# A change to a kernel

A Trainium2 kernel in raw Bass. Each change is traced through the code before it is run; then its result is given, and at the end why.

## The inputs

From the reference program:

~~~python
D_MODEL = 1024
BATCH = 1
SEQ = 1024
DEPTH = 1
HEAD_DIM = 64
D_A = D_MODEL // 4
D_B = 3 * D_MODEL // 8
D_C = 3 * D_MODEL // 8
D_MIX = D_A + D_B + D_C
N_HEADS_A = D_A // HEAD_DIM
N_BLOCKS_B = D_B // HEAD_DIM
N_HEADS_C = D_C // HEAD_DIM
CHUNK = 128
CONV_B = 4
LRU_C = 8.0
LORA_W = 64
LORA_A = 64
LORA_G = 128
D_FF = 2816
CONV_FF = 3
N_MOD = 6
EPS = 1e-6
LN_EPS = 1e-5
GN_EPS = 64e-5
P_A = 2 * D_A
P_B = 2 * D_B
P_C = 3 * D_C + LORA_W + LORA_A + LORA_G
P_IN = P_A + P_B + P_C
_first_inputs = first_inputs
_narrow_inputs = first_inputs
CHUNK_2 = 64
D_MIX_2 = D_MODEL
S5_WIDTH = D_MIX_2 // 2
S5_GROUP = 16
S5_GROUPS = S5_WIDTH // S5_GROUP
S5_STATE = 64
S5_DT_MIN = 0.001
S5_DT_MAX = 0.1
RET_WIDTH = D_MIX_2 - S5_WIDTH
RET_HEADS = 4
RET_DV = RET_WIDTH // RET_HEADS
RET_DK = RET_DV // 2
D_IN = S5_WIDTH + 2 * RET_HEADS * RET_DK + 2 * RET_WIDTH
CONV_W = 3
ROPE_BASE = 10000.0
DEEPNORM_ALPHA = (2.0 * DEPTH) ** 0.25
DEEPNORM_BETA = (8.0 * DEPTH) ** -0.25
def setup_inputs(seed=0):
    out = dict(first_inputs(seed))
    for name, value in second_inputs(seed + 1).items():
        if name != "x":
            out[name + "_2"] = value
    return out
def setup_inputs(seed=0):
    import zlib
    import numpy as np
    out = dict(_drawn_inputs(seed))
    spreads = {}
    factors = {'rwkv_k_k': 2.694, 's5_lambda_re_2': 3.237, 's5_glu_b_2': 8.0, 's5_out_gain_2': 4.303}
    for name, (base, spread) in spreads.items():
        noise = np.random.default_rng([zlib.crc32(name.encode()), seed]).standard_normal(out[name].shape)
        drawn = base * np.exp(spread * noise) if base else spread * noise
        out[name] = __import__('jax').numpy.asarray(drawn.astype(out[name].dtype))
    for name, factor in factors.items():
        out[name] = (out[name] * factor).astype(out[name].dtype)
    return out
~~~

## The kernel

This version passes the check below. Parts that the changes do not touch are left out, as marked.

~~~python
from contextlib import ExitStack
import numpy as np
import concourse.bass as bass
from concourse import mybir
F32 = mybir.dt.float32
BF16 = mybir.dt.bfloat16
F32R = mybir.dt.float32r
I32 = mybir.dt.int32
ALU = mybir.AluOpType
ACT = mybir.ActivationFunctionType
P = 128
D = 1024
S = 1024
# ... lines 14 to 17 left out
EPS = 1e-6
LN_EPS = 1e-5
# ... lines 20 to 40 left out
NVEC = _at
# ... lines 42 to 49 left out
NCONST = _at
# ... lines 51 to 54 left out
        at, n = CONST[name]
# ... lines 56 to 84 left out
    half = 32
# ... lines 86 to 91 left out
def build(nc, a):
    with ExitStack() as ctx:
        sems, counts = {}, {}
        def E(name):
            if name not in sems:
                sems[name] = ctx.enter_context(nc.semaphore(name))
            return sems[name]
        def sb(name, shape, dt=F32):
            return ctx.enter_context(nc.sbuf_tensor(name, shape, dt))
        with nc.sbuf_tensor("work", [P, 47, S], F32) as W:
# ... lines 102 to 109 left out
        par = sb("par", [P, NVEC])
        cst = sb("cst", [P, NCONST])
        sm = sb("small", [P, 320])
# ... lines 113 to 119 left out
        def w(slot):
            if slot >= 48:
                return EX[:, slot - 48, :]
            return W[:, slot, :] if slot < 47 else slot_47[:, :]
        def col(name, i=0, n=1):
            return par[:, COL[name] + i:COL[name] + i + n]
        def const(name):
            at, n = CONST[name]
            return cst[:, at:at + n]
        def small(at, n=1):
            return sm[:, at:at + n]
        def bank(b):
            return PT[b // 2][:, (b % 2) * 512:(b % 2) * 512 + 512]
        MOD, G1, G2, OMM, CLRU, NCLRU, OMKA, EPSC, PMID, PEND, STAT = 0, 48, 56, 64, 76, 80, 84, 88, 92, 116, 140
        RS, KKS, GNS = 220, 232, 248
        X, H = 0, 8
        U, V, T, XR, G, LRU2 = 16, 0, 2, 5, 18, 32
        RR, KK, VV, XWA, XG = 21, 24, 27, 30, 31
        Z, B, GG, BV = 0, 3, (6, 7, 32), (33, 34, 37)
        T1, T2, T3, T4 = 47, 48, 49, 50
        CB, MODRING = 33, 21
        WRAW, HLO = 35, 38
        CA, CB_, CC, CD = (8, 9, 10), (11, 12, 13), (14, 15, 38), (39, 40, 41)
# ... lines 143 to 146 left out
        plan, place, ordinal = [], {}, {}
        n_by = {"act": 0, "dve": 0}
        def use(name, eng):
            n_by[eng] += 1
            place[name] = len(plan)
            ordinal[name] = n_by[eng]
# ... lines 153 to 164 stand in the diff
            use(f"c{j}", "dve")
        BESIDE = (("c1", "c4", "c7"), ("c2", "c5", "c8"), ("o0", "o1", "o2"))
        for i in range(3):
            first, second, third = BESIDE[i]
# ... lines 169 to 184 left out
        for nm in ("ss2", "rb2", "ssf", "rbf"):
# ... lines 186 to 199 left out
        NJOBS2 = len(JOBS2)
        job2 = {nm: n for n, (nm, _) in enumerate(JOBS2)}
        for item in ORDER2:
# ... lines 203 to 209 left out
            else:
                for nm, eng in S5_STEPS[item[0]]:
                    use(f"{nm}{item[1]}", eng)
        for nm, eng in [("sc0", "dve"), ("kt0", "act"), ("sc1", "dve"), ("kt1", "act"), ("sc2", "dve"), ("sc3", "dve"),
# ... lines 214 to 228 stand in the diff
            counts[name] = counts.get(name, 0) + 1
            ins.then_inc(E(name), 1)
            eng.wait_ge(E(name), counts[name])
            return counts[name]
        def filled(eng, name):
            eng.wait_ge(E("pt_filled"), place[name] + 1)
        def emptied(eng, ins, name, who):
            did(eng, ins, f"pt_emptied_{who}")
        def claim(pe, name):
            at = place[name] - 4
# ... lines 239 to 245 stand in the diff
        def p1_raw(n):
            return M27[:, WRAW - 27 + n % 2, :]
        def p1_hi(n):
            return WR[:, n % 3, :]
        def p1_lo(n):
            return M45[:, :, :].rearrange("p a n -> p (a n)").bitcast(BF16)[:, (n % 3) * S:(n % 3) * S + S]
        def hi(slot):
            return HR[:, slot - H, :]
        def top_half(ap):
            return ap.bitcast(BF16)[:, 1::2]
        def lo(slot, i):
            return w(slot + i // 2).bitcast(BF16)[:, (i % 2) * S:(i % 2) * S + S]
        def token_sums(pe, name, src, rhs, n):
            claim(pe, name)
# ... lines 260 to 265 stand in the diff
            pe.wait_ge(E(ready[0]), ready[1])
            for st in range(8):
                ins = pe.matmul(pt(name)[:, st * P:(st + 1) * P], rows(st), const("ident"), start=True, stop=True,
                                skip_group_check=True)
            ins.then_inc(E("pt_filled"), 1)
        def one_row(st):
            return small(RS + st).to_broadcast([P, P])
        def head_rows(pe, name, ready, at):
            claim(pe, name)
            pe.wait_ge(E(ready[0]), ready[1])
            for st in range(8):
                for h in range(2):
                    ins = pe.matmul(pt(name)[h * HD:(h + 1) * HD, st * P:(st + 1) * P],
                                    small(at + 2 * st + h).to_broadcast([P, HD]), const("ident"), start=True, stop=True,
                                    skip_group_check=True)
# ... lines 281 to 284 left out
        def stats_matmuls(pe, name, src, n, weights, ready, per=1):
# ... lines 286 to 294 left out
        def linear(pe, name, weights, rhs_slots, wait=None, ready=None):
# ... lines 296 to 380 left out
            def V_(ins, name="dve_step"):
                return did(dve, ins, name)
# ... lines 383 to 588 left out
        def rstd_act(act, n):
            act.wait_ge(E("rstd_recip"), n)
            did(act, act.activation(small(RS, 8), small(RS, 8), ACT.Sqrt), "rstd_sqrt")
        def rstd_dve(dve, name, scale, eps):
            filled(dve, name)
            did(dve, dve.tensor_scalar(small(RS, 8), pt(name)[:, 0:8], scale, eps, ALU.mult, ALU.add), "pt_emptied_dve")
            did(dve, dve.reciprocal(small(RS, 8), small(RS, 8)), "rstd_recip")
# ... lines 596 to 611 left out
        def after_core_dve(dve):
            def V_(ins, name="dve_step"):
                return did(dve, ins, name)
# ... lines 615 to 617 left out
                V_(dve.tensor_tensor(w(Z + i), w(Z + i), pt(f"gm{i}")[:, :], ALU.subtract), "pt_emptied_dve")
# ... lines 619 to 642 left out
            for k in range(9):
# ... lines 644 to 646 left out
                if k > 0:
                    dve.wait_ge(E("rhs_hi"), 8 + k)
                    V_(dve.scalar_tensor_tensor(lo(HLO, k - 1), w(SQ2[k - 1]), small(MOD + 24 + k - 1),
                                                hi(H + k - 1).bitcast(F32),
                                                ALU.add, ALU.subtract), "rhs_split")
# ... lines 652 to 669 stand in the diff
            return HR[:, k, :] if t == 0 else HR0[:, k, :]
# ... lines 671 to 674 left out
        FH = FT // 2
        WCOLS = FH * P
# ... lines 677 to 679 left out
        def w_hi(n, cols):
            return WR[:, :, :].rearrange("p a n -> p (a n)")[:, (n % 2) * WCOLS:(n % 2) * WCOLS + cols]
        def w_lo(n, cols):
            flat = M45[:, :, :].rearrange("p a n -> p (a n)").bitcast(BF16)
            return flat[:, (n % 2) * WCOLS:(n % 2) * WCOLS + cols]
        def hidden_lo(j):
            return M27[:, j // 2, :].bitcast(BF16)[:, (j % 2) * S:(j % 2) * S + S]
        JOBS = 2 * (2 * FH + 8)
# ... lines 688 to 717 left out
        def ffn_pt(t, n):
            return PT[(FFN_PT[t] + n) % 4]
        def pt_released(at):
            t, half, i = at // JOBS, at % JOBS // (JOBS // 2), at % (JOBS // 2)
            if i < 2 * FH:
                return E("ffn_product" if i % 2 else "ffn_conv"), FT * t + FH * half + i // 2 + 1
            return E("ffn_added"), 16 * t + 8 * half + i - 2 * FH + 1
        def ffn_pe(pe, t):
# ... lines 726 to 749 stand in the diff
                        else:
# ... lines 751 to 760 stand in the diff
                    at = JOBS * t + n
                    pe.wait_ge(E("ffn_w_split"), at + 1)
                    pe.wait_ge(*pt_released(at - 4))
                    for ks in (range(FH - 1), (FH - 1,)):
                        for h in range(2):
                            seq = slice(h * 512, h * 512 + 512)
                            early = m == 0 and h == 0
                            ins = passes(ffn_pt(t, n)[:, seq], n, WCOLS, ks, lambda k: HH[:, k, seq],
                                         lambda k: hidden_lo(k)[:, seq], ks[0] == 0, ks[0] > 0,
                                         (lambda k: pe.wait_ge(E("ffn_hidden"), FT * t + FH * half + k + 1))
# ... lines 771 to 823 left out
        COS_, SIN_, BR, BRS, CLS, TMP = 32, 33, 34, 37, 6, 47
# ... lines 825 to 828 left out
        CL = flat28[:, 0:1152].rearrange("p (g j c) -> p g j c", g=8, j=9)
# ... lines 830 to 843 left out
        KZ, SCS, STB, QX = (28, 29, 30, 31), (32, 33, 37, 34), (5, 6), (22, 23)
        TS, YS, YSLO, YRLO = (38, 39, 40, 41), (16, 17, 18, 19), 38, 28
        RVS = GNS
# ... lines 847 to 869 left out
        def mixer2_sp(sp):
            def load(n):
                if n < NJOBS2:
                    if n < 2:
                        sp.wait_ge(E("ffn_w_split"), JOBS)
                    else:
                        sp.wait_ge(E("w_split"), NJOBS1 + n - 1)
                    sp.dma_start(p2_raw(n), p2_src(n)).then_inc(E(f"w_in{n % 2}"), 16)
# ... lines 878 to 881 left out
            sp.wait_ge(E("ffn_w_used"), JOBS)
            sp.dma_start(w(SCOEF)[:, 512:640], a["s5_cols"]).then_inc(E("s5_in"), 16)
            sp.dma_start(NROW, a["n_row"]).then_inc(E("s5_in"), 16)
            for k in range(8):
                if k < 7:
                    sp.wait_ge(E("x2"), k + 1)
# ... lines 888 to 900 stand in the diff
                        sp.wait_ge(E("pt_emptied_act"), ordinal[f"b2u{q}"])
# ... lines 902 to 911 left out
            sp.dma_start(W[:, GLUW:GLUW + 2, :], a["w_glu"]).then_inc(E("glu_in"), 16)
            filled(sp, "b2g3")
# ... lines 914 to 920 stand in the diff
            ffn_sp(sp, 1, a["w_up_2"], a["w_down_2"])
            for k in range(8):
                sp.wait_ge(E("x4_ready"), k + 1)
                sp.dma_start(a["out"][:, k, :], w(H + k)).then_inc(E("out"), 16)
            sp.wait_ge(E("out"), 128)
        def mixer2_pool(pool):
            def G_(ins, name="pool_step"):
                return did(pool, ins, name)
            def split_lo(n):
                if n < NJOBS2:
                    pool.wait_ge(E("w_hi"), NJOBS1 + n + 1)
                    G_(pool.tensor_tensor(p1_lo(n), p2_raw(n), p1_hi(n).bitcast(F32), ALU.subtract), "w_split")
# ... lines 933 to 953 left out
            def outputs(q):
                if q > 0:
                    pool.wait_ge(E("pt_filled"), place[f"yy{q - 1}"] + 1)
                dst = CL[:, :, 1:9, :]
# ... lines 958 to 961 left out
                dst = view(CLS)
                G_(pool.tensor_tensor(dst, bc(C2, q), pw(PWR, q, False, 1), ALU.mult))
                G_(pool.tensor_tensor(view(TMP), bc(C1, q), pw(PWI, q, False, 1), ALU.mult))
# ... lines 965 to 981 stand in the diff
                elif it[0] == "B" and it[1] < 3:
# ... lines 983 to 989 stand in the diff
                return pe.matmul(o, l, r, start=start, stop=stop, skip_group_check=True)
            def three(o, whi, wlo, xhi, xlo, first, last):
# ... lines 992 to 996 left out
            def proj2(it):
# ... lines 998 to 1000 left out
                for h in range(2):
                    seq = slice(h * 512, h * 512 + 512)
# ... lines 1003 to 1009 left out
                ins.then_inc(E("pt_filled"), 1)
            def first_pair():
                for n in range(2):
# ... lines 1013 to 1019 stand in the diff
                            ins = three(pt(f"b2u{n}")[:, seq], *weights(n, k), hi(H + k)[:, seq], lo(HLO, k)[:, seq],
                                        k == 0, k == 7)
                        if k == 7:
                            ins.then_inc(E("pt_filled"), 1)
            def values(r):
                for v in (2 * r, 2 * r + 1):
                    claim(pe, f"b2v{v}")
                for kp in range(4):
                    n = job2[f"V{r}k{kp}"]
                    pe.wait_ge(E("w_split"), NJOBS1 + n + 1)
                    for s in range(4):
                        tok = slice((4 * r + s) * P, (4 * r + s + 1) * P)
# ... lines 1032 to 1163 left out
            pe.wait_ge(E("pt_emptied_act"), ordinal["roB1"])
            for h in range(4):
                stats_matmuls(pe, f"rm{h}", SCS[h], 1, const("ones"), None)
            ones = const("ones")[:, 0:1]
# ... lines 1168 to 1181 stand in the diff
                    n = job2[f"p{part}{m // 2}"]
                    claim(pe, f"p{m}{part}")
                    if m % 2 == 0:
                        pe.wait_ge(E("w_split"), NJOBS1 + n + 1)
                    for h in range(2):
                        seq = slice(h * 512, h * 512 + 512)
# ... lines 1188 to 1197 left out
                    ins.then_inc(E("pt_filled"), 1)
            out_part("a", lambda k: HR0[:, k, :], lambda k: lo(YSLO, k), "y_s5_split")
            out_part("b", lambda k: HR0[:, 4 + k, :], lambda k: lo(YRLO, k), "y_ret_split")
            for t, sq, base in ((1, range(26, 34), 24), (2, range(0, 8), 32)):
# ... lines 1202 to 1214 stand in the diff
        def mixer2_act(act):
            def A_(dst, src, func, name, **kw):
                return did(act, act.activation(dst, src, func, **kw), name)
            TWO_PI = 6.283185
            ys = a["y_scratch"].rearrange("(g c) (s n) -> s c g n", c=16, s=8)
            def split_hi(n):
                if n < NJOBS2:
                    act.wait_ge(E(f"w_in{n % 2}"), 16 * ((NJOBS1 + 9 - n % 2) // 2 + n // 2 + 1))
                    A_(p1_hi(n), p2_raw(n), ACT.Copy, "w_hi")
            act.wait_ge(E("ffn_w_used"), JOBS)
# ... lines 1225 to 1309 left out
            for h in range(4):
                act.wait_ge(E("pt_emptied_dve"), ordinal[f"rm{h}"])
                A_(w(KZ[h]), w(SCS[h]), ACT.Square, "ret_squares")
# ... lines 1313 to 1325 stand in the diff
                else:
                    act.wait_ge(E("pt_emptied_dve"), ordinal["rs5"])
# ... lines 1328 to 1334 left out
            for t, sq in ((1, range(26, 34)), (2, range(0, 8))):
                for k in range(8):
                    if k < 7:
                        act.wait_ge(E("centered"), 7 * (t - 1) + k + 1)
# ... lines 1339 to 1344 stand in the diff
                        act.wait_ge(E("ln_scaled"), 7 * (t - 1) + k + 1)
                    else:
                        act.wait_ge(E("pt_emptied_dve"), ordinal[f"rl{t}"])
# ... lines 1348 to 1352 left out
        def mixer2_dve(dve):
            def V_(ins, name="dve_step"):
                return did(dve, ins, name)
# ... lines 1356 to 1409 left out
            def tables(q):
# ... lines 1411 to 1419 left out
                V_(dve.tensor_scalar(t, w(SIN_), 0.25, None, ALU.add))
                V_(dve.tensor_scalar(w(GS), t, RND, RND, ALU.add, ALU.subtract))
                V_(dve.tensor_tensor(t, t, w(GS), ALU.subtract), "s5_table_args")
            dve.wait_ge(E("x2_out"), 128)
            tables(0)
            for it in ORDER2:
                if isinstance(it, str):
                    continue
# ... lines 1428 to 1436 left out
                    V_(dve.tensor_tensor(s, s, p, ALU.add), "pt_emptied_dve")
# ... lines 1438 to 1443 left out
                    V_(dve.tensor_tensor(w(TP), w(TP), pt(f"tp{q}")[:, :], ALU.add), "pt_emptied_dve")
# ... lines 1445 to 1449 left out
                    V_(dve.tensor_tensor(w(GS), pt(f"xx{q}")[:, :], w(COS_), ALU.mult), "pt_emptied_dve")
                    filled(dve, f"xs{q}")
                    V_(dve.tensor_tensor(w(BRS), pt(f"xs{q}")[:, :], w(SIN_), ALU.mult), "pt_emptied_dve")
# ... lines 1453 to 1501 left out
            dve.wait_ge(E("pt_emptied_act"), ordinal["glu3"])
# ... lines 1503 to 1507 left out
            def variance(h):
                filled(dve, f"rv{h}")
# ... lines 1510 to 1520 stand in the diff
                    V_(dve.scalar_tensor_tensor(w(YS[m]).rearrange("p (n s) -> p s n", s=8),
# ... lines 1522 to 1537 left out
            for m in range(8):
                filled(dve, f"p{m}a")
                dve.wait_ge(E(f"x_in{3 * (m // 4)}"), 32 if m >= 4 else 48)
                V_(dve.scalar_tensor_tensor(w(H + m), w(H + m), ALPHA, pt(f"p{m}a")[:, :], ALU.mult, ALU.add), "pt_emptied_dve")
            for m in range(8):
                filled(dve, f"p{m}b")
                V_(dve.tensor_tensor(w(H + m), w(H + m), pt(f"p{m}b")[:, :], ALU.add), "pt_emptied_dve")
                add_x(dve, 0, m)
            for t in (1, 2):
                filled(dve, f"lm{t}")
# ... lines 1548 to 1554 stand in the diff
                                                ALU.mult), "ln_scaled" if k < 7 else "pt_emptied_dve")
# ... lines 1556 to 1562 left out
                    ffn_dve(dve, 1, "ffn_conv_w_2", None, ALPHA)
# ... lines 1564 to 1580 stand in the diff
                    sp.wait_ge(E("mod_head"), 16)
# ... lines 1582 to 1584 left out
                sp.dma_start(W[:, at:at + 4, :], a["w_mod"][:, 16 + 4 * g:20 + 4 * g, :])                    .then_inc(E(f"mod_tail_in{g % 2}"), 16)
# ... lines 1586 to 1605 left out
        def _(pool):
            for n in range(NJOBS1):
                pool.wait_ge(E("w_hi"), n + 1)
                did(pool, pool.tensor_tensor(p1_lo(n), p1_raw(n), p1_hi(n).bitcast(F32), ALU.subtract), "w_split")
            core_pool(pool)
            pool.wait_ge(E("pt_emptied_dve"), ordinal["f4"])
            ffn_pool(pool, 0)
            mixer2_pool(pool)
            pool.wait_ge(E("pt_filled"), place["p7b"] + 1)
            ffn_pool(pool, 1)
# ... lines 1616 to 1628 stand in the diff
                if 0 in halves:
                    claim(pe, name)
                    pe.wait_ge(E("w_split"), n + 1)
# ... lines 1632 to 1639 stand in the diff
                        pe.matmul(out, top_half(p1_hi(n))[:, k * P:k * P + P], lo(HLO, k)[:, seq], start=False, stop=False,
                                  skip_group_check=True)
                    for k in range(8):
                        ins = pe.matmul(out, p1_lo(n)[:, k * P:k * P + P], top_half(hi(H + k)[:, seq]), start=False,
# ... lines 1644 to 1687 stand in the diff
            for j in (9, 10, 0, 3, 6):
# ... lines 1689 to 1702 left out
            for i in range(3):
                first, second, third = BESIDE[i]
# ... lines 1705 to 1717 left out
            after_core_pe(pe)
# ... lines 1719 to 1758 stand in the diff
            for i in range(3):
                filled(act, f"xr{i}")
# ... lines 1761 to 1833 left out
        def _(dve):
# ... lines 1835 to 1859 stand in the diff
            V_(dve.tensor_tensor(small(CLRU, 3), small(NCLRU, 3), col("lru_lambda", 0, 3), ALU.max), "lam_abs")
# ... lines 1861 to 1895 left out
                V_(dve.tensor_tensor(vv, vv, w(T + 1)[:, at:at + 256].unsqueeze(1).to_broadcast([P, 8, 256]), op), "v_normed")
# ... lines 1897 to 1908 left out
                    V_(dve.tensor_tensor(w(U + i)[rows], w(U + i)[rows], w(T + 2)[rows], ALU.mult), "dve_step")
# ... lines 1910 to 1925 left out
            V_(dve.tensor_tensor(small(MOD + 16, 32), small(MOD + 16, 32), col("b_mod", 16, 32), ALU.add), "dve_step")
# ... lines 1927 to 1960 left out
                V_(dve.tensor_scalar(small(KKS, 16), pt(f"kks{i}")[:, 0:16], 1e-24, None, ALU.max), "pt_emptied_dve")
                V_(dve.reciprocal(small(KKS, 16), small(KKS, 16)), "kk_recip")
                filled(dve, f"kkb{i}")
                V_(dve.tensor_tensor(kk, kk, pt(f"kkb{i}")[:, :], ALU.mult), "pt_emptied_dve")
# ... lines 1965 to 1978 left out
                V_(dve.tensor_tensor(w(BV[i]), pt(f"bon{i}")[:, :], v, ALU.mult), "pt_emptied_dve")
# ... lines 1980 to 1991 left out
    cols = np.concatenate([rows(g["s5_lambda_re_2"][0]), rows(g["s5_lambda_im_2"][0]), spread(g["s5_log_step_2"][0]),
                           np.tile(g["s5_d_2"][0].reshape(S5_G, 16).T, (8, 1))], 1)
    bc = np.concatenate([stack(bre, bim), stack(bim, bre), stack(cre, cim), stack(cim, cre)], 1).reshape(P, 2, 1024)
    w_in = g["w_in_2"][0]
# ... lines 1996 to 2027 left out
    w_in = g["w_in"][0]
# ... lines 2029 to 2031 left out
        "w_in": tiles(w_in), "w_v": w_in[:, 256:512].reshape(8, P, 256).transpose(1, 0, 2).reshape(P, 2, 1024),
# ... lines 2033 to 2052 left out
~~~

## The check

Each version is built for the chip and then run in the instruction-level simulator with its race detector on. The run must end, and the outputs must be finite and agree with the reference within bounds. A version can fail by a data race, a semaphore race, a deadlock, NaN or inf, wrong values, a read of memory that it has not written, or a refusal by the build. The simulator fills memory that was never written with NaN and refuses most reads of bytes that still belong to an earlier tile.

## Change 1, to the kernel above

~~~diff
--- before.py
+++ after.py
@@ -153,12 +153,14 @@
             plan.append((name, eng))
         def pt(name):
             return PT[place[name] % 4]
-        for nm, eng in [("ss1", "dve"), ("rb1", "dve"), ("uA0", "act"), ("vA0", "act"), ("vA1", "act"), ("uA1", "act"),
-                        ("xr0", "dve"), ("xr1", "dve"), ("xr2", "dve"),
-                        ("mx00", "dve"), ("mx01", "dve"), ("mx10", "dve"), ("mx11", "dve")]:
+        for nm, eng in [("ss1", "act"), ("cs1", "dve"), ("rb1", "dve"), ("uA0", "act"), ("uA1", "act"), ("vA0", "act"),
+                        ("vA1", "act"), ("xr0", "dve"), ("xr1", "dve"), ("xr2", "dve")]:
             use(nm, eng)
         for i in range(3):
             use(f"yg{i}", "act")
+            if i == 0:
+                for nm in ("mx00", "mx01", "mx10", "mx11"):
+                    use(nm, "dve")
             use(f"ra{i}", "act")
             use(f"ix{i}", "act")
         for j in (9, 10, 0, 3, 6):
@@ -214,15 +216,16 @@
                         ("glu0", "act"), ("glu1", "act"), ("glu2", "act"), ("glu3", "act"),
                         ("roA0", "act"), ("roA1", "act"), ("kv0", "dve"), ("kv1", "dve"), ("roB0", "act"), ("roB1", "act"),
                         ("rm0", "dve"), ("rm1", "dve"), ("rm2", "dve"), ("rm3", "dve"), ("rv0", "dve"), ("rv1", "dve"),
-                        ("ss5", "dve"), ("rv2", "dve"), ("rv3", "dve"), ("rs5", "dve"),
-                        ("rr0", "dve"), ("rr1", "dve"), ("rr2", "dve"), ("rr3", "dve")]:
+                        ("rv2", "dve"), ("rv3", "dve"), ("ss5", "dve"), ("rr0", "dve"), ("rr1", "dve"), ("rs5", "dve"),
+                        ("rr2", "dve"), ("rr3", "dve")]:
             use(nm, eng)
         for part in "ab":
             for m in range(8):
                 use(f"p{m}{part}", "dve")
         for t in (1, 2):
             use(f"lm{t}", "dve")
-            use(f"lv{t}", "dve")
+            use(f"lv{t}", "act")
+            use(f"lc{t}", "dve")
             use(f"rl{t}", "dve")
         FFN_PT = [place[nm] + 1 for nm in ("rb2", "rl1")]
         def did(eng, ins, name):
@@ -239,7 +242,7 @@
             if at >= 0:
                 other, who = plan[at]
                 pe.wait_ge(E(f"pt_emptied_{who}"), ordinal[other])
-        JOBS1 = [("uA0", 0), ("vA1", None), ("vA1", None), ("uA1", 1)] + [(f"xr{i}", 4 + i) for i in range(3)] + [
+        JOBS1 = [("uA0", 0), ("uA1", 1), ("vA1", None), ("vA1", None)] + [(f"xr{i}", 4 + i) for i in range(3)] + [
             (f"yg{i}", 7 + i) for i in range(3)] + [(f"c{j}", 10 + j) for j in (9, 10, 0, 3, 6, 1, 4, 7, 2, 5, 8)]
         NJOBS1 = len(JOBS1)
         job1 = {nm: n for n, (nm, _) in enumerate(JOBS1)}
@@ -260,6 +263,25 @@
             for st in range(8):
                 ins = pe.matmul(pt(name)[:, n * st:n * st + n], src[:, st * P:(st + 1) * P], rhs, start=True, stop=True,
                                 skip_group_check=True)
+            ins.then_inc(E("pt_filled"), 1)
+        ROW = 47
+        def row_sums(pe, name, src, counts):
+            claim(pe, name)
+            for k, s in enumerate(src):
+                pe.wait_ge(E("squares"), counts[k])
+                for h in range(2):
+                    ins = pe.matmul(pt(name)[0:1, h * 512:h * 512 + 512], const("ones")[:, 0:1],
+                                    w(s)[:, h * 512:h * 512 + 512], start=(k == 0), stop=(k == 7), skip_group_check=True)
+            ins.then_inc(E("pt_filled"), 1)
+        def row_kept(act, name):
+            filled(act, name)
+            emptied(act, act.activation(w(ROW)[0:1, :], pt(name)[0:1, :], ACT.Copy), name, "act")
+        def row_columns(pe, name, row):
+            claim(pe, name)
+            pe.wait_ge(E("pt_emptied_act"), ordinal[row])
+            for st in range(8):
+                ins = pe.matmul(pt(name)[:, st:st + 1], w(ROW)[0:1, st * P:(st + 1) * P], const("ones")[0:1, 0:1],
+                                start=True, stop=True, skip_group_check=True)
             ins.then_inc(E("pt_filled"), 1)
         def token_rows(pe, name, ready, rows):
             claim(pe, name)
@@ -652,18 +674,13 @@
             ffn_dve(dve, 0, "ffn_conv_w", lambda m: small(MOD + 40 + m), None)
             rstd_dve(dve, "ssf", 1.0 / D, EPS)
             filled(dve, "rbf")
-            for k in range(9):
-                if k < 8:
-                    V_(dve.scalar_tensor_tensor(w(X + k), w(X + k), col("norm_final", k), pt("rbf")[:, :], ALU.mult, ALU.mult),
-                       "x2" if k < 7 else "pt_emptied_dve")
-                if k > 0:
-                    dve.wait_ge(E("rhs_hi"), 16 + k)
-                    V_(dve.tensor_tensor(lo(HLO, k - 1), w(X + k - 1), hi(H + k - 1).bitcast(F32), ALU.subtract), "rhs_split")
+            for k in range(8):
+                V_(dve.scalar_tensor_tensor(w(X + k), w(X + k), col("norm_final", k), pt("rbf")[:, :], ALU.mult, ALU.mult),
+                   "x2" if k < 7 else "pt_emptied_dve")
         def add_square(dve, squares, base, k):
             if k >= 1:
                 dve.wait_ge(E("squares"), base + k + 1)
                 did(dve, dve.tensor_tensor(w(squares[0]), w(squares[0]), w(squares[k]), ALU.add), "square_sums")
-        X_ORDER = (0, 1, 4, 5, 2, 3, 6, 7)
         XSUM = (23, 38)
         XB = (X, H)
         def x_hi(t, k):
@@ -726,24 +743,42 @@
             def claim_first(n):
                 other, who = plan[FFN_PT[t] - 4 + n]
                 pe.wait_ge(E(f"pt_emptied_{who}"), ordinal[other])
-            def passes(out, n, cols, ks, x_hi, x_lo, first, last, wait=None):
+            def passes(out, n, cols, ks, rhs_hi, rhs_lo, first, last, wait=None):
                 for k in ks:
                     if wait:
                         wait(k)
-                    pe.matmul(out, w_hi(n, cols)[:, k * P:k * P + P], x_hi(k), start=first and k == ks[0], stop=False,
+                    pe.matmul(out, w_hi(n, cols)[:, k * P:k * P + P], rhs_hi(k), start=first and k == ks[0], stop=False,
                               skip_group_check=True)
                 for k in ks:
-                    pe.matmul(out, top_half(w_hi(n, cols))[:, k * P:k * P + P], x_lo(k), start=False, stop=False,
+                    pe.matmul(out, top_half(w_hi(n, cols))[:, k * P:k * P + P], rhs_lo(k), start=False, stop=False,
                               skip_group_check=True)
                 for k in ks:
-                    ins = pe.matmul(out, w_lo(n, cols)[:, k * P:k * P + P], top_half(x_hi(k)), start=False,
+                    ins = pe.matmul(out, w_lo(n, cols)[:, k * P:k * P + P], top_half(rhs_hi(k)), start=False,
                                     stop=last and k == ks[-1], skip_group_check=True)
                 return ins
+            def first_pair(t):
+                for n in range(2):
+                    pe.wait_ge(E("ffn_w_split"), JOBS * t + n + 1)
+                    claim_first(n)
+                for k in range(8):
+                    pe.wait_ge(E("rhs_split"), 8 + 8 * t + k + 1)
+                    for n in range(2):
+                        for h in range(2):
+                            seq = slice(h * 512, h * 512 + 512)
+                            ins = passes(ffn_pt(t, n)[:, seq], n, D, (k,), lambda k: x_hi(t, k)[:, seq],
+                                         lambda k: lo(HLO, k)[:, seq], k == 0, k == 7)
+                        if k == 7:
+                            ins.then_inc(E("ffn_w_used"), 1)
             n = 0
             for half in range(2):
                 for j in range(FH):
                     for g in range(2):
                         at = JOBS * t + n
+                        if half == 0 and j == 0:
+                            if g == 0:
+                                first_pair(t)
+                            n += 1
+                            continue
                         pe.wait_ge(E("ffn_w_split"), at + 1)
                         if n >= 4:
                             pe.wait_ge(*pt_released(at - 4))
@@ -751,10 +786,8 @@
                             claim_first(n)
                         for h in range(2):
                             seq = slice(h * 512, h * 512 + 512)
-                            early = half == 0 and j == 0 and g == 0 and h == 0
                             ins = passes(ffn_pt(t, n)[:, seq], n, D, range(8), lambda k: x_hi(t, k)[:, seq],
-                                         lambda k: lo(HLO, k)[:, seq], True, True,
-                                         (lambda k: pe.wait_ge(E("rhs_split"), 8 + 16 * t + k + 1)) if early else None)
+                                         lambda k: lo(HLO, k)[:, seq], True, True)
                         ins.then_inc(E("ffn_w_used"), 1)
                         n += 1
                 for m in range(8):
@@ -888,13 +921,14 @@
                 else:
                     sp.wait_ge(E("pt_emptied_dve"), ordinal["rbf"])
                 sp.dma_start(a["x2_scratch"][:, k, :], w(X + k)).then_inc(E("x2_out"), 16)
+            load(2)
             for it in ORDER2:
                 if isinstance(it, str):
                     for n in jobs_of(it):
-                        load(n + 2)
+                        load(n + 3)
                 if it == "u0":
                     sp.wait_ge(E("x2_out"), 128)
-                    sp.wait_ge(E("rhs_split"), 16 + 8)
+                    sp.wait_ge(E("x2_split"), 8)
                     sp.dma_start(w(RETC)[:, 0:768], a["ret"]).then_inc(E("ret_in"), 16)
                 if it == "q0":
                     for q in range(4):
@@ -914,7 +948,7 @@
             for h in range(2):
                 sp.dma_start(W[:, H + 4 * h:H + 4 * h + 4, :], a["x2_scratch"][:, 4 * h:4 * h + 4, :])\
                     .then_inc(E(f"x_in{3 * h}"), 16)
-            for n in range(job2["pa2"], NJOBS2):
+            for n in range(job2["pa3"], NJOBS2):
                 load(n)
             sp.wait_ge(E("y_ret_split"), 4)
             sp.wait_ge(E("w_split"), NJOBS1 + NJOBS2)
@@ -965,17 +999,21 @@
                 G_(pool.tensor_tensor(dst, dst, view(TMP), ALU.subtract), "cls_ready")
             split_lo(0)
             split_lo(1)
+            for k in range(8):
+                pool.wait_ge(E("rhs_hi"), 16 + k + 1)
+                G_(pool.tensor_tensor(lo(HLO, k), w(X + k), hi(H + k).bitcast(F32), ALU.subtract), "x2_split")
             pool.wait_ge(E("ffn_w_used"), JOBS)
             G_(pool.memset(BPAD, 0.0))
+            split_lo(2)
             pool.wait_ge(E("x2_out"), 128)
-            pool.wait_ge(E("rhs_split"), 16 + 8)
+            pool.wait_ge(E("x2_split"), 8)
             G_(pool.memset(w(P1), 0.0), "s5_zeroed")
             G_(pool.memset(w(P2), 0.0), "s5_zeroed")
             for it in ORDER2:
                 if isinstance(it, str):
                     for n in jobs_of(it):
-                        split_lo(n + 2)
-                    if it == "u3":
+                        split_lo(n + 3)
+                    if it == "u2":
                         pool.wait_ge(E("s5_coefs"), 1)
                         inputs(0)
                         outputs(0)
@@ -983,7 +1021,7 @@
                     inputs(it[1] + 1)
                 elif it[0] == "C" and it[1] < 3:
                     outputs(it[1] + 1)
-            for n in range(job2["pa2"], NJOBS2):
+            for n in range(job2["pa3"], NJOBS2):
                 split_lo(n)
         def mixer2_pe(pe):
             def mm(o, l, r, start=True, stop=True):
@@ -1013,7 +1051,7 @@
                     claim(pe, f"b2u{n}")
                     pe.wait_ge(E("w_split"), NJOBS1 + n + 1)
                 for k in range(8):
-                    pe.wait_ge(E("rhs_split"), 16 + k + 1)
+                    pe.wait_ge(E("x2_split"), k + 1)
                     for n in range(2):
                         for h in range(2):
                             seq = slice(h * 512, h * 512 + 512)
@@ -1168,14 +1206,13 @@
             def variance(h):
                 pe.wait_ge(E("ret_squares"), h + 1)
                 token_sums(pe, f"rv{h}", w(KZ[h]), ones, 1)
-            variance(0)
-            variance(1)
+            for h in range(4):
+                variance(h)
             pe.wait_ge(E("s5_sums"), 3)
             token_sums(pe, "ss5", w(YS[0]), ones, 1)
-            variance(2)
-            variance(3)
-            token_rows(pe, "rs5", ("rstd_sqrt", 4), one_row)
             for h in range(4):
+                if h == 2:
+                    token_rows(pe, "rs5", ("rstd_sqrt", 4), one_row)
                 token_rows(pe, f"rr{h}", ("ret_sqrt", h + 1), lambda st, h=h: small(RVS + 8 * h + st).to_broadcast([P, P]))
             def out_part(part, y_hi, y_lo, split):
                 for m in range(8):
@@ -1202,13 +1239,8 @@
                 if t == 2:
                     pe.wait_ge(E("ffn_added"), 32)
                 stats_matmuls(pe, f"lm{t}", [XSUM[t - 1]], 1, const("ones"), ("x_sums", 7 * t - 1))
-                claim(pe, f"lv{t}")
-                for k in range(8):
-                    pe.wait_ge(E("squares"), base + k + 1)
-                    for st in range(8):
-                        ins = pe.matmul(pt(f"lv{t}")[:, st:st + 1], w(sq[k])[:, st * P:(st + 1) * P], ones,
-                                        start=(k == 0 and st == 0), stop=(k == 7 and st == 7), skip_group_check=True)
-                ins.then_inc(E("pt_filled"), 1)
+                row_sums(pe, f"lv{t}", sq, range(base + 1, base + 9))
+                row_columns(pe, f"lc{t}", f"lv{t}")
                 token_rows(pe, f"rl{t}", ("rstd_sqrt", 4 + t), one_row)
                 if t == 1:
                     ffn_pe(pe, 1)
@@ -1313,13 +1345,10 @@
             for m in range(4):
                 act.wait_ge(E("s5_gated"), m + 1)
                 A_(w(YS[m]), w(TS[m]), ACT.Square, "s5_squares")
-            act.wait_ge(E("ret_recip"), 2)
-            for h in range(2):
+            for h in range(4):
+                act.wait_ge(E("ret_recip"), h + 1)
                 A_(small(RVS + 8 * h, 8), small(RVS + 8 * h, 8), ACT.Sqrt, "ret_sqrt")
             rstd_act(act, 4)
-            act.wait_ge(E("ret_recip"), 4)
-            for h in range(2, 4):
-                A_(small(RVS + 8 * h, 8), small(RVS + 8 * h, 8), ACT.Sqrt, "ret_sqrt")
             for m in range(4):
                 if m < 3:
                     act.wait_ge(E("y_s5"), m + 1)
@@ -1339,6 +1368,7 @@
                     else:
                         act.wait_ge(E("pt_emptied_dve"), ordinal[f"lm{t}"])
                     A_(w(sq[k]), w(H + k), ACT.Square, "squares")
+                row_kept(act, f"lv{t}")
                 rstd_act(act, 4 + t)
                 for k in range(8):
                     if k < 7:
@@ -1510,11 +1540,9 @@
                 V_(dve.tensor_scalar(small(RVS + 8 * h, 8), pt(f"rv{h}")[:, 0:8], 1.0 / P, LN_EPS, ALU.mult, ALU.add),
                    "pt_emptied_dve")
                 V_(dve.reciprocal(small(RVS + 8 * h, 8), small(RVS + 8 * h, 8)), "ret_recip")
-            variance(0)
-            variance(1)
+            for h in range(4):
+                variance(h)
             rstd_dve(dve, "ss5", 1.0 / 512, LN_EPS)
-            variance(2)
-            variance(3)
             filled(dve, "rs5")
             for m in range(5):
                 if m < 4:
@@ -1548,7 +1576,7 @@
                 for k in range(8):
                     V_(dve.scalar_tensor_tensor(w(H + k), pt(f"lm{t}")[:, :], -1.0 / D, w(H + k), ALU.mult, ALU.add),
                        "centered" if k < 7 else "pt_emptied_dve")
-                rstd_dve(dve, f"lv{t}", 1.0 / D, LN_EPS)
+                rstd_dve(dve, f"lc{t}", 1.0 / D, LN_EPS)
                 filled(dve, f"rl{t}")
                 for k in range(8):
                     V_(dve.scalar_tensor_tensor(w(H + k), w(H + k), col(f"ln{t}_g_2", k), pt(f"rl{t}")[:, :], ALU.mult,
@@ -1564,17 +1592,14 @@
         block = ctx.enter_context(nc.Block())
         @block.sync
         def _(sp):
-            for q in range(2):
-                sp.dma_start(W[:, X + 2 * q:X + 2 * q + 2, :], a["xT"][:, 2 * q:2 * q + 2, :]).then_inc(E(f"x_in{q}"), 16)
             sp.dma_start(w(CB), a["c_rows"]).then_inc(E("c_in"), 16)
-            for q in (0, 2):
-                sp.dma_start(W[:, 16 + 4 * q:20 + 4 * q, :] if q < 1 else W[:, 24:28, :],
-                             a["w_mod"][:, 4 * q:4 * q + 4, :]).then_inc(E(f"mod_in{q}"), 16)
+            for q in (2, 3, 0):
+                sp.dma_start(W[:, 16 + 4 * q:20 + 4 * q, :], a["w_mod"][:, 4 * q:4 * q + 4, :]).then_inc(E(f"mod_in{q}"), 16)
             def load(n):
                 nm, at = JOBS1[n]
                 if n >= 2:
                     sp.wait_ge(E("w_split"), n - 1)
-                src = a["w_v"][:, n - 1, :] if at is None else a["w_in"][at]
+                src = a["w_v"][:, n - 2, :] if at is None else a["w_in"][at]
                 sp.dma_start(p1_raw(n), src).then_inc(E(f"w_in{n % 2}"), 16)
             def load_mod(g):
                 if g == 0:
@@ -1616,13 +1641,8 @@
         @block.tensor
         def _(pe):
             pe.wait_ge(E("par_in"), 16)
-            claim(pe, "ss1")
-            for n, k in enumerate(X_ORDER):
-                pe.wait_ge(E("squares"), n + 1)
-                for st in range(8):
-                    ins = pe.matmul(pt("ss1")[:, st:st + 1], w(H + k)[:, st * P:(st + 1) * P], const("ones")[:, 0:1],
-                                    start=(n == 0 and st == 0), stop=(n == 7 and st == 7), skip_group_check=True)
-            ins.then_inc(E("pt_filled"), 1)
+            row_sums(pe, "ss1", range(H, H + 8), range(1, 9))
+            row_columns(pe, "cs1", "ss1")
             token_rows(pe, "rb1", ("rstd_sqrt", 1), one_row)
             def proj(name, halves=(0, 1)):
                 n = job1[name]
@@ -1632,8 +1652,6 @@
                 for h in halves:
                     out, seq = pt(name)[:, h * 512:h * 512 + 512], slice(h * 512, h * 512 + 512)
                     for k in range(8):
-                        if n == 0 and h == 0:
-                            pe.wait_ge(E("rhs_split"), k + 1)
                         pe.matmul(out, p1_hi(n)[:, k * P:k * P + P], hi(H + k)[:, seq], start=(k == 0), stop=False,
                                   skip_group_check=True)
                     for k in range(8):
@@ -1644,44 +1662,62 @@
                                         stop=(k == 7), skip_group_check=True)
                 if 1 in halves:
                     ins.then_inc(E("pt_filled"), 1)
-            proj("uA0")
+            for n in range(2):
+                claim(pe, f"uA{n}")
+                pe.wait_ge(E("w_split"), n + 1)
+            for k in range(8):
+                pe.wait_ge(E("rhs_split"), k + 1)
+                for n in range(2):
+                    for h in range(2):
+                        out, seq = pt(f"uA{n}")[:, h * 512:h * 512 + 512], slice(h * 512, h * 512 + 512)
+                        pe.matmul(out, p1_hi(n)[:, k * P:k * P + P], hi(H + k)[:, seq], start=(k == 0), stop=False,
+                                  skip_group_check=True)
+                        pe.matmul(out, top_half(p1_hi(n))[:, k * P:k * P + P], lo(HLO, k)[:, seq], start=False, stop=False,
+                                  skip_group_check=True)
+                        ins = pe.matmul(out, p1_lo(n)[:, k * P:k * P + P], top_half(hi(H + k)[:, seq]), start=False,
+                                        stop=(k == 7), skip_group_check=True)
+                    if k == 7:
+                        ins.then_inc(E("pt_filled"), 1)
             for g in range(2):
                 claim(pe, f"vA{g}")
                 if g == 0:
-                    pe.wait_ge(E("w_split"), 3)
+                    pe.wait_ge(E("w_split"), 4)
                 for t in range(4):
                     tok = slice((4 * g + t) * P, (4 * g + t + 1) * P)
                     out = pt(f"vA{g}")[:, t * 256:t * 256 + 256]
                     for k in range(8):
                         cols = slice((k % 4) * 256, (k % 4) * 256 + 256)
-                        pe.matmul(out, hi(H + k)[:, tok], p1_hi(1 + k // 4)[:, cols], start=(k == 0), stop=False,
+                        pe.matmul(out, hi(H + k)[:, tok], p1_hi(2 + k // 4)[:, cols], start=(k == 0), stop=False,
                                   skip_group_check=True)
                     for k in range(8):
                         cols = slice((k % 4) * 256, (k % 4) * 256 + 256)
-                        pe.matmul(out, lo(HLO, k)[:, tok], top_half(p1_hi(1 + k // 4))[:, cols], start=False, stop=False,
+                        pe.matmul(out, lo(HLO, k)[:, tok], top_half(p1_hi(2 + k // 4))[:, cols], start=False, stop=False,
                                   skip_group_check=True)
                     for k in range(8):
                         cols = slice((k % 4) * 256, (k % 4) * 256 + 256)
-                        ins = pe.matmul(out, top_half(hi(H + k)[:, tok]), p1_lo(1 + k // 4)[:, cols], start=False,
+                        ins = pe.matmul(out, top_half(hi(H + k)[:, tok]), p1_lo(2 + k // 4)[:, cols], start=False,
                                         stop=(k == 7), skip_group_check=True)
                 ins.then_inc(E("pt_filled"), 1)
-            for name in ("uA1", "xr0", "xr1", "xr2"):
+            for name in ("xr0", "xr1", "xr2"):
                 proj(name)
-            for i in range(2):
-                for hh in range(2):
-                    nm = f"mx{i}{hh}"
-                    claim(pe, nm)
-                    if i == 0 and hh == 0:
-                        pe.wait_ge(E("v_normed"), 2)
-                        pe.wait_ge(E("spatial_masked"), 1)
-                    for st in range(8):
-                        ins = pe.matmul(pt(nm)[:, st * P:(st + 1) * P],
-                                        W[:, V:V + 2, :].rearrange("p a (b n) -> p (a b) n", n=256)[:, st, i * P:(i + 1) * P],
-                                        w(T)[:, (2 * i + hh) * P:(2 * i + hh + 1) * P], start=True, stop=True,
-                                        skip_group_check=True)
-                    ins.then_inc(E("pt_filled"), 1)
+            def mix(i, hh):
+                nm = f"mx{i}{hh}"
+                claim(pe, nm)
+                if i == 0 and hh == 0:
+                    pe.wait_ge(E("v_normed"), 2)
+                    pe.wait_ge(E("spatial_masked"), 1)
+                for st in range(8):
+                    ins = pe.matmul(pt(nm)[:, st * P:(st + 1) * P],
+                                    W[:, V:V + 2, :].rearrange("p a (b n) -> p (a b) n", n=256)[:, st, i * P:(i + 1) * P],
+                                    w(T)[:, (2 * i + hh) * P:(2 * i + hh + 1) * P], start=True, stop=True,
+                                    skip_group_check=True)
+                ins.then_inc(E("pt_filled"), 1)
             for i in range(3):
                 proj(f"yg{i}")
+                if i == 0:
+                    for pair in range(2):
+                        for hh in range(2):
+                            mix(pair, hh)
                 for g, nm in enumerate(("ra", "ix")):
                     linear(pe, f"{nm}{i}", lambda k, g=g, i=i: lru_w[:, g, i, :], [XR + i],
                            lambda i=i: (pe.wait_ge(E("pt_emptied_dve"), ordinal[f"xr{i}"]), pe.wait_ge(E("lru_w_in"), 16)))
@@ -1719,40 +1755,39 @@
             mixer2_pe(pe)
         @block.scalar
         def _(act):
-            for q in (2, 3):
+            for q in range(4):
                 act.dma_start(W[:, X + 2 * q:X + 2 * q + 2, :], a["xT"][:, 2 * q:2 * q + 2, :]).then_inc(E(f"x_in{q}"), 16)
-            act.dma_start(cst[:, :], a["const"]).then_inc(E("par_in"), 16)
-            for q in (1, 3):
-                act.dma_start(W[:, 16 + 4 * q:20 + 4 * q, :], a["w_mod"][:, 4 * q:4 * q + 4, :]).then_inc(E(f"mod_in{q}"), 16)
-                if q == 1:
-                    act.dma_start(par[:, :], a["vectors"]).then_inc(E("vec_in"), 16)
+                if q == 0:
+                    act.dma_start(cst[:, :], a["const"]).then_inc(E("par_in"), 16)
+            act.dma_start(par[:, :], a["vectors"]).then_inc(E("vec_in"), 16)
+            act.dma_start(W[:, 20:24, :], a["w_mod"][:, 4:8, :]).then_inc(E("mod_in1"), 16)
             def split_hi(n):
                 if n < NJOBS1:
                     act.wait_ge(E(f"w_in{n % 2}"), 16 * (n // 2 + 1))
                     did(act, act.activation(p1_hi(n), p1_raw(n), ACT.Copy), "w_hi")
-            for n, k in enumerate(X_ORDER):
+            act.wait_ge(E("c_in"), 16)
+            did(act, act.activation(w(CB), w(CB), ACT.Silu), "c_act")
+            for k in range(8):
                 act.wait_ge(E(f"x_in{k // 2}"), 16)
                 did(act, act.activation(w(H + k), w(X + k), ACT.Square), "squares")
-                if n == 3:
-                    act.wait_ge(E("c_in"), 16)
-                    did(act, act.activation(w(CB), w(CB), ACT.Silu), "c_act")
+            row_kept(act, "ss1")
             rstd_act(act, 1)
             split_hi(0)
+            split_hi(1)
             for k in range(8):
                 if k < 7:
                     act.wait_ge(E("h_scaled"), k + 1)
                 else:
                     act.wait_ge(E("pt_emptied_dve"), ordinal["rb1"])
                 did(act, act.activation(hi(H + k), w(X + k), ACT.Identity, bias=small(MOD + k)), "rhs_hi")
-            split_hi(1)
             split_hi(2)
             def tile_done(name):
                 if name == "vA1":
-                    split_hi(4)
                     split_hi(5)
+                    split_hi(6)
                 elif name in job1:
                     split_hi(job1[name] + 3)
-            for nm, dst in (("uA0", U), ("vA0", V), ("vA1", V + 1), ("uA1", U + 1)):
+            for nm, dst in (("uA0", U), ("uA1", U + 1), ("vA0", V), ("vA1", V + 1)):
                 filled(act, nm)
                 emptied(act, act.activation(w(dst), pt(nm)[:, :], ACT.Gelu_apprx_tanh), nm, "act")
                 tile_done(nm)
@@ -1835,25 +1870,33 @@
             def V_(ins, name="dve_step"):
                 return did(dve, ins, name)
             dve.wait_ge(E("c_act"), 1)
-            for n, q in enumerate((0, 1, 3, 2)):
+            def mod_head(q):
                 dve.wait_ge(E(f"mod_in{q}"), 16)
                 for m in range(4 * q, 4 * q + 4):
                     V_(dve.tensor_tensor_reduce(w(16 + m), w(16 + m), w(CB), 1.0, 0.0, ALU.mult, ALU.add, small(MOD + m)),
                        "mod_head")
-                if n == 1:
-                    rstd_dve(dve, "ss1", 1.0 / D, EPS)
+                if q < 2:
+                    V_(dve.tensor_tensor(small(MOD + 4 * q, 4), small(MOD + 4 * q, 4), col("b_mod", 4 * q, 4), ALU.add))
+            def scaled(k):
+                V_(dve.scalar_tensor_tensor(w(X + k), w(X + k), small(G1 + k), pt("rb1")[:, :], ALU.mult, ALU.mult),
+                   "h_scaled" if k < 7 else "pt_emptied_dve")
+            mod_head(2)
+            mod_head(3)
             dve.wait_ge(E("vec_in"), 16)
-            V_(dve.tensor_tensor(small(MOD, 16), small(MOD, 16), col("b_mod", 0, 16), ALU.add))
+            V_(dve.tensor_tensor(small(MOD + 8, 8), small(MOD + 8, 8), col("b_mod", 8, 8), ALU.add))
             V_(dve.scalar_tensor_tensor(small(G1, 8), small(MOD + 8, 8), 1.0, col("norm_mix", 0, 8), ALU.add, ALU.mult))
+            rstd_dve(dve, "cs1", 1.0 / D, EPS)
+            mod_head(0)
             filled(dve, "rb1")
-            for k in range(9):
-                if k < 8:
-                    V_(dve.scalar_tensor_tensor(w(X + k), w(X + k), small(G1 + k), pt("rb1")[:, :], ALU.mult, ALU.mult),
-                       "h_scaled" if k < 7 else "pt_emptied_dve")
-                if k > 0:
-                    dve.wait_ge(E("rhs_hi"), k)
-                    V_(dve.scalar_tensor_tensor(lo(HLO, k - 1), w(X + k - 1), small(MOD + k - 1), hi(H + k - 1).bitcast(F32),
-                                                ALU.add, ALU.subtract), "rhs_split")
+            for k in range(4):
+                scaled(k)
+            mod_head(1)
+            for k in range(8):
+                if k < 4:
+                    scaled(k + 4)
+                dve.wait_ge(E("rhs_hi"), k + 1)
+                V_(dve.scalar_tensor_tensor(lo(HLO, k), w(X + k), small(MOD + k), hi(H + k).bitcast(F32), ALU.add,
+                                            ALU.subtract), "rhs_split")
             V_(dve.tensor_scalar(small(OMM, 11), col("rwkv_mu", 0, 11), -1.0, 1.0, ALU.mult, ALU.add))
             V_(dve.tensor_scalar(small(OMKA, 3), col("rwkv_k_a", 0, 3), -1.0, 1.0, ALU.mult, ALU.add))
             V_(dve.tensor_scalar(small(NCLRU, 3), col("lru_lambda", 0, 3), -1.0, None, ALU.mult))
~~~

### Trace

Step 1. Hunks in order.
- Plan list: ss1 becomes an "act" tile, cs1 is new, uA1 moves ahead of vA0, and mx00..mx11 follow yg0.
- Late plan: now rv0..rv3, ss5, rr0, rr1, rs5, rr2, rr3; lv{t} becomes act and lc{t} is new.
- JOBS1: uA1 is job 1, the two v jobs are 2 and 3.
- New helpers row_sums, row_kept, row_columns; ROW = 47.
- x2 scaling: the DVE split is dropped; X_ORDER is dropped.
- FFN: first_pair interleaves two jobs; the rhs_split base is 8 + 8t.
- Mixer 2 SP: load(2) comes early, lookahead is 3, x2_split is waited on.
- Mixer 2 Pool: makes x2_split, split_lo(2) early, lookahead 3, inputs(0) at u2.
- Mixer 2 PE: x2_split waits; variance, rs5 and rr reordered; lv by row_sums.
- Mixer 2 ACT and DVE: four variances first, then ss5; row_kept; lc.
- Head of kernel: DMA queues, mod_head order, split order, uA pair, mix.

Step 2. Are the row sums legal? `pt(name)[0:1, h * 512:h * 512 + 512]` takes stationary [128,1] and moving [128,512], giving [1,512] fp32, exactly one bank. The Trainium skill's PSUM page limits one matmul output to one bank and asks for first_mm on the first of a group. k=0 starts each of the two banks, k=1..6 add, k=7 stops. ACT copies row 0 into `w(ROW)[0:1, :]`. row_columns multiplies [1,128] by [1,1] into columns 0..7, after `pe.wait_ge(E("pt_emptied_act"), ordinal[row])`. Only written elements are read: rstd_dve takes `[:, 0:8]`. The parameter named counts hides the outer dict, but row_sums never uses the outer dict itself. Legal.

Step 3. Head counts. ACT empties ss1 (1), uA0 (2), uA1 (3), vA0 (4), vA1 (5), which is the plan's order. DVE empties cs1 (1), then rb1 (2) at scaled(7). ACT's last rhs_hi waits for ordinal["rb1"] = 2. The first four scaled calls follow mod_head(0), and scaled(4..7) follow mod_head(1), so the bias small(MOD + k) is final before h_scaled reaches k+1. Job rings: uA0 done gives split_hi(3), ring 0; uA1 gives 4, ring 1; vA1 gives 5 and 6, rings 2 and 0, whose jobs 2 and 3 vA1 has just consumed. vA waits for w_split 4, reachable once uA0 is filled. `n - 2` gives w_v rows 0 and 1. Closed.

Step 4. FFN. first_pair claims n = 0 and 1. For t=1 these are plan[place rl1 - 3] = lm1 (dve) and lv1 (act), both emptied by the engines named in the plan. JOBS is 60, a multiple of 4, so tile rotation holds. rhs_split holds 8 from the head, 8 from FFN 0 and none from x2, so t=1 waits for 17..24, which agrees with 8 + 8t + k + 1. Jobs 0 and 1 each raise ffn_w_used once, in order.

Step 5. Does moving the x2 split to Pool lose an order? Pool reads w(X+k) up to x2_split 8. SP's RETC load and Pool's P1 and P2 memsets wait for x2_split. DVE's `dve.wait_ge(E("x2_out"), 128)` followed by `tables(0)` does not; earlier DVE's own splits stood in front. Any table slot within 0..7 would then race with Pool's reads. The slot of GS and the first lines of tables are left out, so this stays a possible race only.

Step 6. Lookahead 3. load(2) waits for w_split NJOBS1+1, given by split_lo(0), which precedes Pool's x2 work. split_lo(2) waits for w_hi NJOBS1+3. ACT's calls to split_hi in the item loop are left out, so the matching distance cannot be read.

Step 7. The late tiles. Let N be ordinal["ss5"] on dve. The new plan gives rr0 = N+1, rr1 = N+2, rs5 = N+3, rr2 = N+4, rr3 = N+5. PE fills in that same order, so `filled` is consistent. In what order does DVE empty? The printed DVE code is variance(0..3), `rstd_dve(dve, "ss5", ...)`, then directly `filled(dve, "rs5")` and `for m in range(5):`. No rr tile is emptied between ss5 and that loop. The rest of the loop and the rr consumers lie in left-out, hence unchanged, lines. Under the old plan rs5 was numbered immediately before rr0, and the old claims and ACT's wait on ordinal["rs5"] rest on DVE emptying rs5 first. So DVE still empties rs5 before rr0, and that increment brings pt_emptied_dve only to N+1.

Step 8. Who waits on the number? ACT prints, for m = 0, 1, 2, a wait on y_s5 m+1, and for m = 3 `act.wait_ge(E("pt_emptied_dve"), ordinal["rs5"])`, now N+3. Running it: DVE m=0, 1, 2 raise y_s5 to 3, and ACT produces its first three outputs. DVE m=3 raises pt_emptied_dve to N+1. ACT's m=3 wait needs N+3, so rr0 and rr1 must be emptied too. DVE then enters m=4. The fifth trip has no m < 4 part; its shape, as in the head loop over 9, is the low split of tile 3, which needs ACT's m=3 output first. The wait itself is in left-out lines, but the split subtracts what ACT writes. DVE therefore waits for ACT, and ACT for two DVE increments that come after this loop. Nothing else raises pt_emptied_dve.

Step 9. Can PE break the cycle? PE runs rr0, rr1, rs5, rr2, rr3. rr3 sits four places after rr0 and its claim waits for ordinal rr0 = N+1, which the rs5 increment meets falsely. PE would thus overwrite rr0's tile before DVE has read it. If the cycle did not stop the run, that would be a data race. It adds no increment to pt_emptied_dve, so the cycle holds. out_part "a" needs y_s5_split 4 and blocks as well.

Step 10. Remaining places. Variances: ret_recip 1..4 feeds ret_sqrt 1..4, then rstd_act 4; DVE issues ss5 after rv3, so this part agrees. LN: lm, lv, lc, rl are claimed in plan order, and row 47 is rewritten for t=2 only after lv2 is filled, which follows lc1 on PE. SP's loads from pa3 onward match a lookahead of 3.

Step 11. Weighing. The plan numbers rs5 after rr0 and rr1 while DVE still empties it first, and ACT's m=3 wait on N+3 then closes a cycle with DVE on every schedule. The Pool read against DVE's tables in step 5 is earlier in time but depends on unseen slots. The forecast is a hang in the second mixer's output stage, with a data race as the runner-up.

Verdict before the run: it deadlocks (chance of passing: 12 in 100).

### Result

The version failed with a data race.

~~~text
RaceCondition: Single-core race (core 0)
WRITE(work) without proper synchronization with prior op READ(work) which is Pool instruction #211, but this WRITE is only synchronized with Pool instructions through #204.
Prior Instruction I-1101 :  PL TensorTensor wait:S[rhs_hi]>=22 out=[dt.bfloat16@work_set+82944:[[96256, 128], [1, 1024]]] in=[dt.float32@work_set+5120:[[48128, 128], [1, 1024]], dt.float32@rhs_rounded_set+5120:[[8192, 128], [1, 1024]]] op=AluOpType.subtract  update:S[x2_split]++1
Current Instruction I-18661 : DVE TensorScalarPtr wait:S[dve_step]>=205 out=[dt.float32@work_set+5120:[[48128, 128], [1, 1024]]] in=[dt.float32@work_set+32768:[[48128, 128], [1, 1024]], 12582912, 12582912] op0=AluOpType.add reverse0=False op1=AluOpType.subtract reverse1=False apply_transpose=False is_tensor_scalar_addr=False is_scalar_tensor_tensor=False is_tensor_tensor_scan=False negate_second_output=False  update:S[dve_step]++1
~~~

## Trying a fix

Step 5 found it: DVE I-18661, `tables(0)` writing `w(GS)` at work+5120, slot 5, races Pool #211, the k=5 split reading `w(X + 5)`; DVE knows Pool through #204. DVE must wait for `x2_split` 8. Steps 7 to 9's `rs5` order likely hangs next, so it moves before `rr0`.

~~~diff
--- before.py
+++ after.py
@@ -217,5 +217,5 @@
                         ("roA0", "act"), ("roA1", "act"), ("kv0", "dve"), ("kv1", "dve"), ("roB0", "act"), ("roB1", "act"),
                         ("rm0", "dve"), ("rm1", "dve"), ("rm2", "dve"), ("rm3", "dve"), ("rv0", "dve"), ("rv1", "dve"),
-                        ("rv2", "dve"), ("rv3", "dve"), ("ss5", "dve"), ("rr0", "dve"), ("rr1", "dve"), ("rs5", "dve"),
+                        ("rv2", "dve"), ("rv3", "dve"), ("ss5", "dve"), ("rs5", "dve"), ("rr0", "dve"), ("rr1", "dve"),
                         ("rr2", "dve"), ("rr3", "dve")]:
             use(nm, eng)
@@ -1212,5 +1212,5 @@
             token_sums(pe, "ss5", w(YS[0]), ones, 1)
             for h in range(4):
-                if h == 2:
+                if h == 0:
                     token_rows(pe, "rs5", ("rstd_sqrt", 4), one_row)
                 token_rows(pe, f"rr{h}", ("ret_sqrt", h + 1), lambda st, h=h: small(RVS + 8 * h + st).to_broadcast([P, P]))
@@ -1452,4 +1452,5 @@
                 V_(dve.tensor_tensor(t, t, w(GS), ALU.subtract), "s5_table_args")
             dve.wait_ge(E("x2_out"), 128)
+            dve.wait_ge(E("x2_split"), 8)
             tables(0)
             for it in ORDER2:
~~~

Pool's splits need only `rhs_hi` and its first weight splits, none of which waits for `tables(0)`, so the new wait closes the race without a cycle. With `rs5` filled and numbered before `rr0`, the count ACT awaits again matches DVE's likely order. The claims follow the plan. What remains is the lookahead of 3 against ACT's left-out `split_hi` calls, and row 47's other users. Passing is more likely than not. Chance of passing: 72 in 100.

The patched version passed the check.

The run confirms that the patch cures the race: `x2_split` 8 puts Pool's reads before the tables, though the patched version was not run on a chip. DVE gives up overlapping the tables with Pool's splits. Placing `rs5` before `rr0` takes back one part of the reordering. That hunk rests on left-out `rr` consumers, and no run tested it alone, so the predicted hang is not proven.

## Why change 1 failed

A wait orders a later write only after the accesses that it covers. `dve.wait_ge(E("x2_out"), 128)` covers SP's stores out of `w(X + k)`, not Pool's reads. In the first kernel DVE made the splits itself, raising `rhs_split` in its own stream before the tables. The deciding rule is the message's; the Trainium skill's "Trainium Architecture — The Big Picture" agrees that engines synchronise only through semaphores. A chip could therefore let DVE overwrite X + 5 first and give wrong low parts; not run.

The trace in hindsight. Step 5 found the very pair of accesses, then left it as "a possible race only" because the slot of GS is not printed. Printed code said more: DVE waits for all 128 of `x2_out` before `tables(0)`. Those DMAs only read `w(X + k)`, so the wait is strong evidence that the tables reuse X slots. The race also lies well before the second mixer's output stage, so step 11 ranked the two wrongly.

The deadlock of steps 7 to 9 is neither confirmed nor refuted. The race stopped the version first, and its m = 4 trip rests on unprinted lines. The patched version has `rs5` ahead of `rr0` in the plan and on PE, so it lacks that numbering mismatch.

To carry over. When a read moves to another engine, find each later writer of those bytes that the old engine's own waits protected, and check that it is ordered after the new reader's access, by a wait on that reader or through another chain of waits. An existing wait on a different reader of the same slots, like `x2_out` here, is evidence that the writer reuses them.
